# A change to a kernel

A Trainium2 kernel in Tile for eight cores. Each change is traced through the code before it is run; then its result is given, and at the end why.

## The inputs

From the reference program:

~~~python
D_MODEL = 1024
BATCH = 1
SEQ = 256
DEPTH = 2
HEAD_DIM = 64
ATT_WIDTH = D_MODEL // 2
ATT_HEADS = ATT_WIDTH // HEAD_DIM
SG_WIDTH = D_MODEL // 4
SG_GROUPS = 4
SG_GROUP_DIM = SG_WIDTH // SG_GROUPS
CONV_WIDTH = D_MODEL // 4
MIX_WIDTH = ATT_WIDTH + SG_WIDTH + CONV_WIDTH
Q_OFF = 0
K_OFF = Q_OFF + ATT_WIDTH
V_OFF = K_OFF + ATT_WIDTH
SGU_OFF = V_OFF + ATT_WIDTH
SGV_OFF = SGU_OFF + SG_WIDTH
CA_OFF = SGV_OFF + SG_WIDTH
CG_OFF = CA_OFF + CONV_WIDTH
IN_COLS = CG_OFF + CONV_WIDTH
MOBA_BLOCK = 256
MOBA_TOPK = 3
Q_CHUNK = 128
SG_CHUNK = 128
CONV_TAPS = 31
ROPE_THETA = 10000.0
N_EXPERTS = 16
N_EXPERT_GROUPS = 4
EXPERTS_PER_GROUP = N_EXPERTS // N_EXPERT_GROUPS
TOP_K = 2
D_EXPERT = D_MODEL // 2
LN_EPS = 1e-5
NEG = -1e30
DEEPNORM_ALPHA = (2.0 * DEPTH) ** 0.25
DEEPNORM_BETA = (8.0 * DEPTH) ** -0.25
kernel_name = "hymba_moba_gmlp_conformer_grouped_moe"
_drawn_inputs = setup_float32
def setup_float32(seed: int = 0) -> dict:
    key = jax.random.key(0)
    ks = jax.random.split(key, 24)
    f32 = jnp.float32
    nrm = lambda k, shape, sc: jax.random.normal(k, shape, f32) * sc
    gain = lambda k, shape: 1.0 + 0.02 * jax.random.normal(k, shape, f32)
    return {
        "x": jax.random.normal(ks[0], (BATCH, SEQ, D_MODEL), f32),
        "ln_in_g": gain(ks[1], (D_MODEL,)),
        "ln_in_b": nrm(ks[2], (D_MODEL,), 0.02),
        "w_in": nrm(ks[3], (DEPTH, D_MODEL, IN_COLS), D_MODEL ** -0.5),
        "w_out": nrm(ks[4], (DEPTH, MIX_WIDTH, D_MODEL), MIX_WIDTH ** -0.5 * DEEPNORM_BETA),
        "sg_ln_g": gain(ks[5], (DEPTH, SG_WIDTH)),
        "sg_ln_b": nrm(ks[6], (DEPTH, SG_WIDTH), 0.02),
        "sg_w": nrm(ks[7], (DEPTH, SG_GROUPS, SG_CHUNK, SG_CHUNK), SG_CHUNK ** -0.5),
        "sg_b": gain(ks[8], (DEPTH, SG_GROUPS, SG_CHUNK)),
        "conv_w": nrm(ks[9], (DEPTH, CONV_TAPS, CONV_WIDTH), CONV_TAPS ** -0.5),
        "conv_b": nrm(ks[10], (DEPTH, CONV_WIDTH), 0.02),
        "conv_ln_g": gain(ks[11], (DEPTH, CONV_WIDTH)),
        "conv_ln_b": nrm(ks[12], (DEPTH, CONV_WIDTH), 0.02),
        "ln_mix_g": gain(ks[13], (DEPTH, D_MODEL)),
        "ln_mix_b": nrm(ks[14], (DEPTH, D_MODEL), 0.02),
        "w_router": nrm(ks[15], (D_MODEL, N_EXPERTS), D_MODEL ** -0.5),
        "router_bias": nrm(ks[16], (N_EXPERTS,), 0.01),
        "w_gate": nrm(ks[17], (DEPTH, N_EXPERTS, D_MODEL, D_EXPERT), D_MODEL ** -0.5),
        "w_up": nrm(ks[18], (DEPTH, N_EXPERTS, D_MODEL, D_EXPERT), D_MODEL ** -0.5),
        "w_down": nrm(ks[19], (DEPTH, N_EXPERTS, D_EXPERT, D_MODEL), D_EXPERT ** -0.5 * DEEPNORM_BETA),
        "ln_ffn_g": gain(ks[20], (DEPTH, D_MODEL)),
        "ln_ffn_b": nrm(ks[21], (DEPTH, D_MODEL), 0.02),
    }
def setup_float32(seed=0):
    import zlib
    import numpy as np
    out = dict(_drawn_inputs(seed))
    spreads = {}
    factors = {'sg_ln_g': 14.596,
     'sg_ln_b': 17.202,
     'sg_b': 4.627,
     'conv_b': 3.012,
     'conv_ln_g': 4.413,
     'conv_ln_b': 8.0}
    for name, (base, spread) in spreads.items():
        noise = np.random.default_rng([zlib.crc32(name.encode()), seed]).standard_normal(out[name].shape)
        drawn = base * np.exp(spread * noise) if base else spread * noise
        out[name] = __import__('jax').numpy.asarray(drawn.astype(out[name].dtype))
    for name, factor in factors.items():
        out[name] = (out[name] * factor).astype(out[name].dtype)
    return out
def setup_inputs():
    return {k: jnp.asarray(v).astype(jnp.bfloat16) for k, v in setup_float32(0).items()}
~~~

## The kernel

This version passes the check below.

~~~python
import numpy as np
import ml_dtypes
from concourse import mybir
import concourse.bass as bass
BF = mybir.dt.bfloat16
F32 = mybir.dt.float32
I32 = mybir.dt.int32
ALU = mybir.AluOpType
ACTF = mybir.ActivationFunctionType
AX = mybir.AxisListType
GROUPS = [list(range(8))]
ALL = ("core_a", "core_b", "hbm")
ALPHA = float((2.0 * 2) ** 0.25)
EPS = 1e-5
C_GELU = 0.7978845608028654
def input_shard_spec():
    return {
        "x": (None, ALL, None),
        "sg_w": (None, None, ("core_b", "hbm"), None),
        "sg_b": (None, None, ("core_b", "hbm")),
        "w_gate": (None, ALL, None, None),
        "w_up": (None, ALL, None, None),
        "w_down": (None, ALL, None, None),
    }
def _consts():
    bf = ml_dtypes.bfloat16
    ident = np.eye(128, dtype=np.float32)
    ones = np.ones((128, 128), np.float32)
    q = np.arange(128)
    tri = (q[:, None] < q[None, :]).astype(np.float32)
    iota = np.tile(np.arange(1, 129, dtype=np.float32)[None, :], (128, 1))
    cmask = np.where(q[None, :] <= q[:, None], 0.0, -1e30).astype(np.float32)
    cb = np.concatenate([ident, ones / 1024.0, ones / 256.0, ones, cmask, tri, iota], axis=1).astype(bf)
    inv = 10000.0 ** (-np.arange(32, dtype=np.float32) / 32)
    ang = np.arange(256, dtype=np.float32)[:, None] * inv[None, :]
    cos = np.cos(ang).T
    sin = np.sin(ang).T
    c64 = np.concatenate([cos, cos], 0)
    s64 = np.concatenate([-sin, sin], 0)
    rope = np.concatenate(
        [np.concatenate([c64 * 0.125, c64], 0), np.concatenate([s64 * 0.125, s64], 0)], axis=1
    ).astype(np.float32)
    pid, t, hf, c, r, p = np.ogrid[:8, :32, :2, :2, :4, :16]
    m = (c == pid // 4) & (32 * r + 16 * hf + p <= 32 * (pid % 4) + t)
    return cb, rope, m.reshape(256, 256).astype(np.float32).astype(bf)
def kernel(tc, ins, outs):
    nc = tc.nc
    cb_np, rope_np, tril_np = _consts()
    cb_d = nc.inline_tensor(cb_np, name="k_cb")
    rope_d = nc.inline_tensor(rope_np, name="k_rope")
    tril_d = nc.inline_tensor(tril_np, name="k_tril")
    pid = nc.partition_id()
    with (
        tc.sbuf_pool(name="cst", bufs=1) as cp,
        tc.sbuf_pool(name="wts", bufs=1) as wp,
        tc.sbuf_pool(name="act", bufs=1) as ap,
        tc.sbuf_pool(name="tmp", bufs=1) as tp,
        tc.psum_pool(name="ps", bufs=8) as pp,
        tc.manual_schedule(engines={mybir.EngineType.Activation, mybir.EngineType.PE, mybir.EngineType.DVE}),
    ):
        V, S, G, T = nc.vector, nc.scalar, nc.gpsimd, nc.tensor
        def ps(shape, dt=F32):
            return pp.tile(shape, dt, name="ps", tag="ps")
        DEP = mybir.DependencyInfo(mybir.DependencyClass.Sync, mybir.DependencyReason.DATA)
        def load(out, in_, after=None):
            d = nc.sync.dma_start(out=out, in_=in_)
            if after is not None:
                tc.add_manual_dep(d.ins, after.ins.name, DEP, reason="load behind send")
            return d
        x_sb = ap.tile([32, 1024], BF, name="x_sb", tag="ot")
        load(x_sb[:], ins["x"][0])
        cb = cp.tile([128, 896], BF, name="cb")
        load(cb[:], cb_d[:, :])
        ident, o1024, o256, ones, cmask, tri, iota = (cb[:, i * 128 : (i + 1) * 128] for i in range(7))
        pa0 = cp.tile([16, 128], BF, name="pa0")
        load(pa0[0:8, :], ins["ln_in_g"][:].rearrange("(r c) -> r c", c=128))
        load(pa0[8:16, :], ins["ln_in_b"][:].rearrange("(r c) -> r c", c=128))
        pb = cp.tile([124, 128], BF, name="pb")
        locs = {}
        def load_loc(l, parts, after=None):
            if l not in locs:
                locs[l] = wp.tile([128, 8, 1024], BF, name=f"loc{l}", tag="loc")
            w = ins["w_in"][l].rearrange("(k p) c -> p k c", p=128)
            for i in parts:
                load(locs[l][:, :, i * 256 : (i + 1) * 256], w[:, :, 1536 + i * 256 : 1792 + i * 256], after)
        def load_qkv(l, after=None):
            w = ins["w_in"][l].rearrange("(k p) c -> p k c", p=128)
            qk = wp.tile([128, 8, 2, 64], BF, name=f"qk{l}", tag="qk")
            load(qk[:, :, 0, :], w[:, :, bass.ds(pid * 64, 64)], after)
            load(qk[:, :, 1, :], w[:, :, bass.ds(pid * 64 + 512, 64)], after)
            qs = wp.tile([128, 8, 2, 64], BF, name=f"qs{l}", tag="qs")
            G.tensor_copy(qs[:, :, :, 0:32], qk[:, :, :, 32:64])
            G.tensor_copy(qs[:, :, :, 32:64], qk[:, :, :, 0:32])
            v = wp.tile([128, 8, 2, 64], BF, name=f"wv{l}", tag="wv")
            return qk, qs, v
        def load_v(l, v, after=None):
            w = ins["w_in"][l].rearrange("(k p) c -> p k c", p=128)
            load(v[:, :, 0, :], w[:, :, bass.ds(pid * 64 + 1024, 64)], after)
            G.tensor_copy(v[:, :, 1, :], v[:, :, 0, :])
        wos = {}
        def load_out(l, parts, after=None):
            if l not in wos:
                wos[l] = wp.tile([128, 8, 1024], BF, name=f"wo{l}", tag="wo")
            w = ins["w_out"][l].rearrange("(k p) c -> p k c", p=128)
            for i in parts:
                load(wos[l][:, 2 * i : 2 * i + 2, :], w[:, 2 * i : 2 * i + 2, :], after)
        moe = {}
        def load_exp(l, nm, e, after=None):
            key = {"g": "w_gate", "u": "w_up", "d": "w_down"}[nm]
            shp = [128, 4, 1024] if nm == "d" else [128, 8, 512]
            w = wp.tile(shp, BF, name=f"w{nm}{l}{e}", tag=f"wd{e}" if nm == "d" else f"w{nm}{l}{e}")
            src = ins[key][l, e].rearrange("(k p) f -> p k f", p=128)
            n = shp[1] // 2
            for i in range(2):
                load(w[:, i * n : (i + 1) * n, :], src[:, i * n : (i + 1) * n, :], after)
            moe[(l, nm, e)] = w
        load_loc(0, (2, 3, 1))
        load(pb[:], ins["conv_w"][:, :, :].flatten().rearrange("(r c) -> r c", c=128))
        qkv = load_qkv(0)
        paA = cp.tile([8, 128], BF, name="paA")
        paB = cp.tile([76, 128], BF, name="paB")
        rw = cp.tile([1, 272], BF, name="rw")
        wr_b = cp.tile([128, 8, 16], BF, name="wr_b")
        sgw = ap.tile([32, 2, 4, 128], BF, name="sgw", tag="fr1")
        tril = cp.tile([32, 256], BF, name="tril")
        rope = cp.tile([128, 2, 256], F32, name="rope")
        off = {}
        r = 0
        for n in ("sg_ln_g", "sg_ln_b", "conv_ln_g", "conv_ln_b", "conv_b", "ln_mix_g", "ln_mix_b", "ln_ffn_g", "ln_ffn_b"):
            off[n] = r
            r += 16 if n.startswith("ln") else 4
        nrow = r
        def load_rows(names, tr):
            for n in names:
                m = 16 if n.startswith("ln") else 4
                o = off[n]
                dst = paA[o : o + m, :] if o < 8 else paB[o - 8 : o - 8 + m, :]
                load(dst, ins[n][:, :].flatten().rearrange("(r c) -> r c", c=128), tr)
        epst = cp.tile([128, 2], F32, name="epst")
        G.memset(epst[:, 0:1], EPS)
        G.memset(epst[:, 1:2], 4 * EPS)
        S.preload_act_table_set("natural_log_exp_and_others")
        def bcast(apx, n):
            return apx.unsqueeze(1).to_broadcast([128, n, apx.shape[-1]])
        class Norm:
            def __init__(self, z, n, ones_ap, gb, nm, eps=0):
                self.z, self.n, self.o, self.nm, self.eps = z, n, ones_ap, nm, eps
                self.g, self.b = (a.unsqueeze(2).to_broadcast([128, n, 32]) for a in gb)
            def squares(self):
                self.zz = tp.tile([128, self.n, 2, 32], BF, name=f"zz{self.nm}")
                V.tensor_copy(self.zz[:, :, 0, :], self.z)
                S.activation(self.zz[:, :, 1, :], self.z, ACTF.Square)
            def sums(self):
                self.st = ps([128, 64])
                for k in range(self.n):
                    T.matmul(self.st[:], self.o, self.zz[:, k].rearrange("p a t -> p (a t)"), start=(k == 0), stop=(k == self.n - 1))
            def rstd(self):
                self.var = tp.tile([128, 32], F32, name=f"var{self.nm}")
                S.activation(self.var[:], self.st[:, 0:32], ACTF.Square)
                V.tensor_tensor(self.var[:], self.st[:, 32:64], self.var[:], op=ALU.subtract)
                S.activation(self.var[:], self.var[:], ACTF.Ln, bias=epst[:, self.eps : self.eps + 1])
                S.activation(self.var[:], self.var[:], ACTF.Exp, scale=-0.5)
            def center(self):
                self.d = tp.tile([128, self.n, 32], F32, name=f"d{self.nm}")
                V.tensor_tensor(self.d[:], self.z, bcast(self.st[:, 0:32], self.n), op=ALU.subtract)
                V.tensor_tensor(self.d[:], self.d[:], self.g, op=ALU.mult)
            def scale(self):
                V.tensor_tensor(self.d[:], self.d[:], bcast(self.var[:], self.n), op=ALU.mult)
            def shift(self, out, eng=None):
                (eng or V).tensor_tensor(out, self.d[:], self.b, op=ALU.add)
        def coll(dst, dst_ap, src_ap, **kw):
            with tc.collective(replica_groups=GROUPS, shared_outs=[dst[:]], sems=1) as cc:
                inc = cc.remote_dma_broadcast_einops(dst_ap, src_ap, remote_sem=cc.sems[0], **kw)
                cc.wait_inc(cc.sems[0], inc, acquire=[dst[:]])
                return cc.last_trigger
        def split(dst_hi, dst_lo, src):
            V.tensor_copy(dst_hi, src)
            V.tensor_tensor(dst_lo, src, dst_hi, op=ALU.subtract)
        pT0 = cp.tile([128, 16], F32, name="pT0")
        tx = ps([128, 8, 32], BF)
        for k in range(8):
            T.transpose(tx[:, k, :], x_sb[:, k * 128 : (k + 1) * 128], ident[0:32, 0:32])
        h_own = ap.tile([128, 8, 32], F32, name="h_own0", tag="h_own")
        hb = ap.tile([128, 8, 32], BF, name="hb0", tag="hb")
        xz = ap.tile([128, 8, 32], F32, name="xz", tag="z")
        V.tensor_copy(xz[:], tx[:])
        ln = Norm(xz[:], 8, o1024, (pT0[:, 0:8], pT0[:, 8:16]), "8")
        ln.squares()
        ln.sums()
        t = ps([128, 16], BF)
        T.transpose(t[:], pa0[:], ident[0:16, 0:16])
        V.tensor_copy(pT0[:], t[:])
        ln.rstd()
        ln.center()
        ln.scale()
        ln.shift(hb[:])
        ln.shift(h_own[:])
        S.preload_act_table_set("exp_and_others")
        cwT = cp.tile([128, 124], F32, name="cwT")
        t = ps([128, 124], BF)
        T.transpose(t[:], pb[:], ident[0:124, 0:124])
        V.tensor_scalar(cwT[:], t[:], 0.5, None, op0=ALU.mult)
        def taps(l, h):
            return cwT[:, l * 62 : (l + 1) * 62].rearrange("p (j h) -> p h j", h=2)[:, h]
        def diag_pool(dg, l, h, step):
            for j in range(0, 31, step):
                m = min(step, 31 - j)
                G.tensor_tensor(
                    dg[:, h, j : j + m, :],
                    ident.unsqueeze(1).to_broadcast([128, m, 128]),
                    taps(l, h)[:, j : j + m].unsqueeze(2).to_broadcast([128, m, 128]),
                    op=ALU.mult,
                )
        def diag_dve(dg, l, h):
            for j in range(31):
                V.tensor_scalar(dg[:, h, j, :], ident, taps(l, h)[:, j : j + 1], None, op0=ALU.mult)
        diag = wp.tile([128, 2, 31, 128], BF, name="dg0", tag="dg")
        pT = cp.tile([128, 96], F32, name="pT")
        wrg = cp.tile([128, 2, 8, 16], F32, name="wrg")
        gwb = cp.tile([32, 4, 16], F32, name="gwb")
        rbias = cp.tile([32, 16], F32, name="rbias")
        wsT = cp.tile([128, 2, 4, 2, 32], BF, name="wsT")
        nident = cp.tile([32, 32], F32, name="nident")
        def prm(name, l, n=8):
            return pT[:, off[name] + n * l : off[name] + n * l + n]
        def prepare_rows(pa, o, n):
            t = ps([128, 96], BF)
            T.transpose(t[:, 0:n], pa[:], ident[0:n, 0:n])
            V.tensor_copy(pT[:, o : o + n], t[:, 0:n])
        def prepare_mixer():
            sgm = ap.tile([32, 8, 256], BF, name="sgm", tag="fs")
            sgv = sgw[:].rearrange("t l g (r h p) -> t (l g) h r p", h=2, p=16)
            for h in range(2):
                for c in range(2):
                    o = h * 128 + c * 64
                    G.tensor_tensor(
                        sgm[:, :, o : o + 64].rearrange("t a (r p) -> t a r p", p=16),
                        sgv[:, :, h],
                        tril[:, o : o + 64].rearrange("t (r p) -> t r p", p=16).unsqueeze(1).to_broadcast([32, 8, 4, 16]),
                        op=ALU.mult,
                    )
            t = ps([128, 16, 32], BF)
            for a in range(8):
                for h in range(2):
                    T.transpose(t[:, a * 2 + h, :], sgm[:, a, h * 128 : (h + 1) * 128], ident[0:32, 0:32])
            S.activation(wsT[:], t[:].rearrange("p (l g h) t -> p l g h t", l=2, g=4), ACTF.Copy)
        def prepare_router():
            onef = cp.tile([128, 32], F32, name="onef")
            G.memset(onef[:], 1.0)
            G.tensor_scalar(nident[:], ident[0:32, 0:32], -1.0, None, op0=ALU.mult)
            wsum = cp.tile([128, 4, 16], F32, name="wsum")
            wrx = tp.tile([128, 8, 16], F32, name="wrx")
            for l in range(2):
                V.tensor_tensor(wrg[:, l], wr_b[:], prm("ln_mix_g", l).unsqueeze(2).to_broadcast([128, 8, 16]), op=ALU.mult)
                V.tensor_reduce(wsum[:, l, :], wrg[:, l].rearrange("p k e -> p e k"), axis=AX.X, op=ALU.add)
                V.tensor_tensor(wrx[:], wr_b[:], prm("ln_mix_b", l).unsqueeze(2).to_broadcast([128, 8, 16]), op=ALU.mult)
                V.tensor_reduce(wsum[:, 2 + l, :], wrx[:].rearrange("p k e -> p e k"), axis=AX.X, op=ALU.add)
            t = ps([32, 80])
            T.matmul(t[:, 0:64], onef[:], wsum[:].rearrange("p a e -> p (a e)"), start=True, stop=True)
            T.matmul(t[:, 64:80], ones[0:1, 0:32], rw[:, 0:16], start=True, stop=True)
            V.tensor_copy(gwb[:].rearrange("p a e -> p (a e)"), t[:, 0:64])
            V.tensor_scalar(rbias[:], t[:, 64:80], 0.5, None, op0=ALU.add)
        Hp = cp.tile([128, 8, 8, 32], BF, name="Hp")
        gr = cp.tile([128, 9, 2, 2, 32], BF, name="gr")
        G.memset(gr[:, 0], 0.0)
        def gather_h(hb):
            return coll(Hp, Hp[:].rearrange("p r k t -> p r (k t)"), hb[:].rearrange("p k t -> p (k t)"), repeat="R p f -> S p R f")
        for l in range(2):
            tr = gather_h(hb)
            if l == 0:
                load_v(0, qkv[2], tr)
                load(rope[:], rope_d[:, :].rearrange("p (a t) -> p a t", a=2), tr)
                load_rows(("sg_ln_g", "sg_ln_b"), tr)
            else:
                load_out(1, (2, 3), tr)
            qk, qs, wv = qkv
            loc = locs[l]
            hl = ap.tile([128, 8, 2, 32], BF, name="hl", tag="hl")
            S.activation(hl[:, :, 0, :], h_own[:], ACTF.Copy)
            V.tensor_tensor(hl[:, :, 1, :], h_own[:], hb[:], op=ALU.subtract)
            if l == 0:
                diag_pool(diag, 0, 0, 8)
                diag_dve(diag, 0, 1)
            def own_cols(base, n):
                p = ps([128, n, 2, 32])
                for m in range(n):
                    for k in range(8):
                        T.matmul(p[:, m].rearrange("p a t -> p (a t)"), loc[:, k, base + m * 128 : base + (m + 1) * 128], hl[:, k].rearrange("p a t -> p (a t)"), start=(k == 0), stop=(k == 7))
                return p
            def join(nm, p, n):
                o = ap.tile([128, n, 32], F32, name=nm, tag=nm)
                V.tensor_copy(o[:], p[:, :, 1, :])
                V.tensor_tensor(o[:], o[:], p[:, :, 0, :], op=ALU.add)
                return o
            def gelu_inner(nm, x):
                o = ap.tile([128, 2, 32], F32, name=nm, tag=nm)
                S.activation(o[:], x[:], ACTF.Square)
                V.tensor_scalar(o[:], o[:], 0.044715, 1.0, op0=ALU.mult, op1=ALU.add)
                V.tensor_tensor(o[:], o[:], x[:], op=ALU.mult)
                return o
            pga = own_cols(512, 4)
            pvv = own_cols(256, 2)
            ga_ = join("ga_", pga, 4)
            tg = ap.tile([128, 2, 32], F32, name="tg", tag="tg")
            S.activation(tg[:], ga_[:, 2:4, :], ACTF.Tanh, scale=0.5)
            glu = ap.tile([128, 2, 32], F32, name="glu", tag="glu")
            V.scalar_tensor_tensor(glu[:], tg[:], 1.0, ga_[:, 0:2, :], op0=ALU.add, op1=ALU.mult)
            gs_ = ap.tile([128, 2, 2, 32], BF, name="gs_", tag="gs_")
            split(gs_[:, :, 0, :], gs_[:, :, 1, :], glu[:])
            tr = coll(gr, gr[:, 1:9].rearrange("p r a b t -> p r (a b t)"), gs_[:].rearrange("p a b t -> p (a b t)"), repeat="R p f -> S p R f")
            if l == 0:
                load_loc(0, (0,), tr)
                load(wr_b[:], ins["w_router"][:, :].rearrange("(k p) e -> p k e", p=128), tr)
                load(rw[:, 0:16], ins["router_bias"][:].unsqueeze(0), tr)
                load(sgw[:], ins["sg_w"][:, :, :, :].rearrange("l g t s -> t l g s"), tr)
                load(tril[:], tril_d[bass.ds(pid * 32, 32), :], tr)
                load_rows(("conv_ln_g", "conv_ln_b", "conv_b", "ln_mix_g", "ln_mix_b", "ln_ffn_g", "ln_ffn_b"), tr)
                load(rw[:, 16:272], ins["sg_b"][:, :, :].flatten().unsqueeze(0), tr)
            else:
                load_out(1, (0, 1), tr)
            vv = join("vv", pvv, 2)
            gsv = gelu_inner("gsv", vv)
            S.activation(gsv[:], gsv[:], ACTF.Tanh, scale=C_GELU)
            S.preload_act_table_set("natural_log_exp_and_others")
            gv = ap.tile([128, 2, 32], F32, name="gv", tag="gv")
            V.scalar_tensor_tensor(gv[:], gsv[:], 1.0, vv[:], op0=ALU.add, op1=ALU.mult)
            pqk = ps([128, 2, 256])
            for s_, w_ in ((0, qk), (1, qs)):
                for k in range(8):
                    T.matmul(pqk[:, s_, :], w_[:, k].rearrange("p a c -> p (a c)"), Hp[:, :, k, :], start=(k == 0), stop=(k == 7))
            pv = ps([128, 256])
            for k in range(8):
                T.matmul(pv[:], wv[:, k].rearrange("p a c -> p (a c)"), Hp[:, :, k, :], start=(k == 0), stop=(k == 7))
            puu = own_cols(0, 2)
            if l == 0:
                prepare_rows(paA, 0, 8)
            lnv = Norm(gv[:], 2, o256, (prm("sg_ln_g", l, 2), prm("sg_ln_b", l, 2)), "v", eps=1)
            lnv.squares()
            lnv.sums()
            rt = ap.tile([128, 2, 256], F32, name="rt", tag="rt")
            V.tensor_tensor(rt[:], pqk[:], rope[:], op=ALU.mult)
            vT = ap.tile([128, 256], BF, name="vT", tag="vT")
            S.activation(vT[:], pv[:], ACTF.Copy)
            qT = ap.tile([64, 256], BF, name="qT", tag="qT")
            kT = ap.tile([64, 256], BF, name="kT", tag="kT")
            V.tensor_tensor(qT[:], rt[0:64, 0, :], rt[0:64, 1, :], op=ALU.add)
            V.tensor_tensor(kT[:], rt[64:128, 0, :], rt[64:128, 1, :], op=ALU.add)
            lnv.rstd()
            lnv.center()
            if l == 0:
                prepare_rows(paB, 8, nrow - 8)
            sc = ps([128, 384])
            T.matmul(sc[:, 0:128], ident, cmask, start=True, stop=False)
            T.matmul(sc[:, 0:128], qT[:, 0:128], kT[:, 0:128], start=False, stop=True)
            T.matmul(sc[:, 256:384], ident, cmask, start=True, stop=False)
            T.matmul(sc[:, 256:384], qT[:, 128:256], kT[:, 128:256], start=False, stop=True)
            T.matmul(sc[:, 128:256], qT[:, 128:256], kT[:, 0:128], start=True, stop=True)
            lnv.scale()
            vn = ap.tile([128, 2, 32], F32, name="vn", tag="vn")
            lnv.shift(vn[:])
            vhl = ap.tile([128, 2, 2, 32], BF, name="vhl", tag="vhl")
            split(vhl[:, 0], vhl[:, 1], vn[:])
            gw = ap.tile([128, 2, 2, 64], BF, name="gw", tag="gw")
            G.tensor_copy(gw[:, :, :, 32:64], gs_[:])
            V.tensor_copy(gw[:, :, :, 0:32], gr[:, bass.ds(pid, 1)].rearrange("p o a b t -> p (o a) b t"))
            nm = tp.tile([128, 2], F32, name="nm")
            V.tensor_reduce(nm[:, 0:1], sc[:, 0:128], axis=AX.X, op=ALU.max, negate=True)
            V.tensor_reduce(nm[:, 1:2], sc[:, 128:384], axis=AX.X, op=ALU.max, negate=True)
            cv = ps([128, 2, 2, 32])
            def conv(h):
                for j in range(31):
                    T.matmul(cv[:, h], diag[:, h, j, :], gw[:, h, :, 2 + j : 34 + j], start=(j == 0), stop=(j == 30))
            conv(0)
            pvt = ps([128, 2, 128], BF)
            for a in range(2):
                T.transpose(pvt[:, a, :], vT[:, a * 128 : (a + 1) * 128], ident)
            vtp = ps([32, 2, 256], BF)
            for a in range(2):
                for h in range(2):
                    T.transpose(vtp[:, a, h * 128 : (h + 1) * 128], vhl[:, a, h, :], ident)
            conv(1)
            P = ap.tile([128, 384], BF, name="P", tag="P")
            sm = tp.tile([128, 2], F32, name="sm")
            S.activation(P[:, 0:128], sc[:, 0:128], ACTF.Exp, bias=nm[:, 0:1], accum_out=sm[:, 0:1])
            S.activation(P[:, 128:384], sc[:, 128:384], ACTF.Exp, bias=nm[:, 1:2], accum_out=sm[:, 1:2])
            vh = ap.tile([32, 2, 256], BF, name="vh", tag="vh")
            V.tensor_copy(vh[:], vtp[:])
            if l == 0:
                prepare_router()
            va = ap.tile([128, 2, 2, 256], BF, name="va", tag="fr0")
            tr = coll(va, va[:].rearrange("p h a c -> p h (a c)"), vh[:].rearrange("p a c -> p (a c)"), repeat="R (h p) f -> S (R p) h f", sizes={"h": 2, "p": 16})
            vd = ap.tile([128, 2, 128], BF, name="vd", tag="vd")
            S.activation(vd[:], pvt[:], ACTF.Copy)
            if l == 0:
                load_out(0, (2, 3), tr)
            else:
                load_exp(1, "g", 0, tr)
            uu = join("uu", puu, 2)
            gsu = gelu_inner("gsu", uu)
            S.activation(gsu[:], gsu[:], ACTF.Exp, scale=-2.0 * C_GELU)
            rc = tp.tile([128, 2], F32, name="rc")
            V.reciprocal(rc[:], sm[:])
            V.tensor_scalar(P[:, 0:128], P[:, 0:128], rc[:, 0:1], None, op0=ALU.mult)
            V.tensor_scalar(P[:, 128:384], P[:, 128:384], rc[:, 1:2], None, op0=ALU.mult)
            V.tensor_scalar(gsu[:], gsu[:], 1.0, None, op0=ALU.add)
            V.reciprocal(gsu[:], gsu[:])
            V.tensor_tensor(gsu[:], gsu[:], uu[:], op=ALU.mult)
            if l == 0:
                prepare_mixer()
            zc = ap.tile([128, 2, 32], F32, name="zc", tag="zc")
            V.tensor_tensor(zc[:], cv[:, :, 0, :], prm("conv_b", l, 2).unsqueeze(2).to_broadcast([128, 2, 32]), op=ALU.add)
            V.tensor_tensor(zc[:], cv[:, :, 1, :], zc[:], op=ALU.add)
            lnc = Norm(zc[:], 2, o256, (prm("conv_ln_g", l, 2), prm("conv_ln_b", l, 2)), "c")
            lnc.squares()
            ptp = ps([128, 384], BF)
            for i in range(3):
                T.transpose(ptp[:, i * 128 : (i + 1) * 128], P[:, i * 128 : (i + 1) * 128], ident)
            lnc.sums()
            PT = ap.tile([128, 384], BF, name="PT", tag="PT")
            V.tensor_copy(PT[:], ptp[:])
            yp = ps([128, 256])
            T.matmul(yp[:, 0:128], vd[:, 0, :], PT[:, 0:128], start=True, stop=True)
            T.matmul(yp[:, 128:256], vd[:, 0, :], PT[:, 128:256], start=True, stop=False)
            T.matmul(yp[:, 128:256], vd[:, 1, :], PT[:, 256:384], start=False, stop=True)
            ya = ap.tile([128, 8, 32], BF, name="ya", tag="ya")
            S.activation(ya[:].rearrange("p s t -> p (s t)"), yp[:], ACTF.Copy)
            yr = ap.tile([128, 8, 32], BF, name="yr", tag="yr")
            tr = coll(yr, yr[:], ya[:], rearrange="R p S f -> S p R f")
            if l == 0:
                load_out(0, (0, 1), tr)
                load_exp(0, "g", 0, tr)
                load_exp(0, "u", 0, tr)
                load_exp(0, "g", 1, tr)
                load_exp(0, "u", 1, tr)
            else:
                load_exp(1, "u", 0, tr)
                load_exp(1, "g", 1, tr)
                load_exp(1, "u", 1, tr)
            yh = ap.tile([128, 4, 2, 32], BF, name="yh", tag="yh")
            lnc.rstd()
            lnc.center()
            lnc.scale()
            hc = ap.tile([128, 2, 32], F32, name="hc", tag="hc")
            lnc.shift(hc[:])
            th = ap.tile([128, 2, 32], F32, name="th", tag="th")
            S.activation(th[:], hc[:], ACTF.Exp, scale=-1.0)
            V.tensor_scalar(th[:], th[:], 1.0, None, op0=ALU.add)
            V.reciprocal(th[:], th[:])
            V.tensor_tensor(th[:], th[:], hc[:], op=ALU.mult)
            split(yh[:, 2:4, 0, :], yh[:, 2:4, 1, :], th[:])
            ysf = ap.tile([128, 2, 32], F32, name="ysf", tag="ysf")
            pm = [ps([128, 32]) for _ in range(2)]
            for g in range(4):
                o = pm[g // 2][(g % 2) * 64 : (g % 2) * 64 + 64, :]
                T.matmul(o, ones[0:1, 0:64], rw[:, 16 + l * 128 + g * 32 : 48 + l * 128 + g * 32], start=True, stop=False)
                for i in range(4):
                    T.matmul(o, va[:, i // 2, i % 2, g * 64 : (g + 1) * 64], wsT[:, l, g, i // 2, :], start=False, stop=(i == 3))
            for h in range(2):
                V.tensor_tensor(ysf[:, h, :], pm[h][:], gsu[:, h, :], op=ALU.mult)
            split(yh[:, 0:2, 0, :], yh[:, 0:2, 1, :], ysf[:])
            wo = wos[l]
            mx = ps([128, 8, 2, 32])
            yt = ap.tile([128, 4, 32], BF, name="yt", tag="yt")
            yrv = yr[:].rearrange("p (i b) t -> p i b t", b=2)
            V.tensor_copy(yt[0:64], yrv[0:64, :, 0, :])
            V.tensor_copy(yt[64:128], yrv[64:128, :, 1, :])
            for i in (2, 3):
                for d in range(8):
                    T.matmul(mx[:, d].rearrange("p a t -> p (a t)"), wo[:, 4 + i, d * 128 : (d + 1) * 128], yh[:, i].rearrange("p a t -> p (a t)"), start=(i == 2 and d == 0), stop=False, skip_group_check=True)
            for d in range(8):
                for i in range(4):
                    T.matmul(mx[:, d, 0, :], wo[:, i, d * 128 : (d + 1) * 128], yt[:, i, :], start=False, stop=False, skip_group_check=True)
            for i in (0, 1):
                for d in range(8):
                    T.matmul(mx[:, d].rearrange("p a t -> p (a t)"), wo[:, 4 + i, d * 128 : (d + 1) * 128], yh[:, i].rearrange("p a t -> p (a t)"), start=False, stop=(i == 1 and d == 7), skip_group_check=True)
            z = ap.tile([128, 8, 32], F32, name="z", tag="z")
            V.scalar_tensor_tensor(z[:], h_own[:], ALPHA, mx[:, :, 0, :], op0=ALU.mult, op1=ALU.add)
            V.tensor_tensor(z[:], z[:], mx[:, :, 1, :], op=ALU.add)
            h_mid = ap.tile([128, 8, 32], F32, name="h_mid", tag="h_mid")
            hmb = ap.tile([128, 8, 32], BF, name="hmb", tag="hb")
            ln = Norm(z[:], 8, o1024, (prm("ln_mix_g", l), prm("ln_mix_b", l)), "8")
            ln.squares()
            ln.sums()
            pr = ps([32, 16])
            for k in range(8):
                T.matmul(pr[:], z[:, k, :], wrg[:, l, k, :], start=(k == 0), stop=(k == 7))
            ln.rstd()
            S.preload_act_table_set("exp_and_others")
            ln.center()
            junk = tp.tile([32, 32], F32, name="junk")
            mt = tp.tile([32, 2], F32, name="mt")
            V.scalar_tensor_tensor(junk[:], ln.st[0:32, 0:32], 1.0, ident[0:32, 0:32], op0=ALU.mult, op1=ALU.mult, accum_out=mt[:, 0:1])
            lg = tp.tile([32, 16], F32, name="lg")
            V.scalar_tensor_tensor(lg[:], gwb[:, l, :], mt[:, 0:1], pr[:], op0=ALU.mult, op1=ALU.subtract)
            def half(h):
                a, o = slice(4 * h, 4 * h + 4), htm[:, 512 * h : 512 * h + 512]
                V.tensor_tensor(ln.d[:, a], ln.d[:, a], bcast(ln.var[:], 4), op=ALU.mult)
                V.tensor_tensor(hmb[:, a], ln.d[:, a], ln.b[:, a], op=ALU.add)
                t_ = ps([32, 512], BF)
                for k in range(4):
                    T.transpose(t_[:, k * 128 : (k + 1) * 128], hmb[:, 4 * h + k, :], ident)
                return o, t_
            htm = ap.tile([32, 1040], BF, name="htm", tag="htm")
            h0 = half(0)
            V.scalar_tensor_tensor(junk[:], ln.var[0:32, :], 1.0, nident[:], op0=ALU.mult, op1=ALU.mult, accum_out=mt[:, 1:2])
            h1 = half(1)
            V.scalar_tensor_tensor(lg[:], lg[:], mt[:, 1:2], gwb[:, 2 + l, :], op0=ALU.mult, op1=ALU.add)
            sg = tp.tile([32, 16], F32, name="sg")
            S.activation(sg[:], lg[:], ACTF.Tanh, scale=0.5)
            bi = tp.tile([32, 16], F32, name="bi")
            V.scalar_tensor_tensor(bi[:], sg[:], 0.5, rbias[:], op0=ALU.mult, op1=ALU.add)
            for o, t_ in (h0, h1):
                S.activation(o, t_[:], ACTF.Copy)
            V.tensor_scalar(sg[:], sg[:], 0.5, 0.5, op0=ALU.mult, op1=ALU.add)
            b4 = bi[:].rearrange("p (g e) -> p g e", e=4)
            pr6 = tp.tile([32, 4, 6], F32, name="pr6")
            b22 = bi[:].rearrange("p (g a b) -> p g a b", a=2, b=2)
            V.tensor_tensor(pr6[:, :, 0:2], b4[:, :, 0:2], b4[:, :, 2:4], op=ALU.add)
            V.tensor_tensor(pr6[:, :, 2:4], b22[:, :, :, 0], b22[:, :, :, 1], op=ALU.add)
            V.tensor_tensor(pr6[:, :, 4:5], b4[:, :, 0:1], b4[:, :, 3:4], op=ALU.add)
            V.tensor_tensor(pr6[:, :, 5:6], b4[:, :, 1:2], b4[:, :, 2:3], op=ALU.add)
            gs = tp.tile([32, 4], F32, name="gs")
            V.tensor_reduce(gs[:], pr6[:], axis=AX.X, op=ALU.max)
            gm = tp.tile([32, 1], F32, name="gm")
            V.tensor_reduce(gm[:], gs[:], axis=AX.X, op=ALU.max)
            pen = tp.tile([32, 4], F32, name="pen")
            V.tensor_scalar(pen[:], gs[:], gm[:], -1e9, op0=ALU.is_lt, op1=ALU.mult)
            mb = tp.tile([32, 16], F32, name="mb")
            V.tensor_tensor(mb[:].rearrange("p (g e) -> p g e", e=4), b4, pen[:].unsqueeze(2).to_broadcast([32, 4, 4]), op=ALU.add)
            m8 = tp.tile([32, 8], F32, name="m8")
            V.max(out=m8[:], in_=mb[:])
            ga = tp.tile([32, 16], F32, name="ga")
            gsum = tp.tile([32, 1], F32, name="gsum")
            V.scalar_tensor_tensor(ga[:], mb[:], m8[:, 1:2], sg[:], op0=ALU.is_ge, op1=ALU.mult, accum_out=gsum[:])
            V.reciprocal(gsum[:], gsum[:])
            V.tensor_scalar(htm[:, 1024:1040], ga[:], gsum[:], 0.5, op0=ALU.mult, op1=ALU.mult)
            Ht = ap.tile([128, 2, 1040], BF, name="Ht", tag="Ht")
            tr = coll(Ht, Ht[:], htm[:], repeat="R (h p) f -> S (R p) h f", sizes={"h": 2, "p": 16})
            if l == 0:
                load_exp(0, "d", 0, tr)
                load_exp(0, "d", 1, tr)
                load_loc(1, (1, 0, 2, 3), tr)
                qkv = load_qkv(1, tr)
                load_v(1, qkv[2], tr)
            else:
                load_exp(1, "d", 0, tr)
                load_exp(1, "d", 1, tr)
            ln.shift(h_mid[:])
            gall = Ht[:, :, bass.ds(pid * 2 + 1024, 2)]
            mk = tp.tile([128, 2, 2], BF, name="mk")
            V.tensor_scalar(mk[:], gall, 0.0, None, op0=ALU.not_equal)
            gsel = tp.tile([128, 2, 2], F32, name="gsel")
            V.tensor_copy(gsel[:], gall)
            pp_ = ps([128, 2, 2])
            T.matmul(pp_[:].rearrange("p c e -> p (c e)"), tri, mk[:].rearrange("p c e -> p (c e)"), start=True, stop=False, skip_group_check=True)
            T.matmul(pp_[:, 1, :], ones, mk[:, 0, :], start=False, stop=True, skip_group_check=True)
            pos = tp.tile([128, 4], F32, name="pos")
            V.scalar_tensor_tensor(pos[:], pp_[:].rearrange("p c e -> p (c e)"), 1.0, mk[:].rearrange("p c e -> p (c e)"), op0=ALU.add, op1=ALU.mult)
            pcnt = ps([1, 2])
            T.matmul(pcnt[:], ones[:, 0:1], mk[:, 0, :], start=True, stop=False)
            T.matmul(pcnt[:], ones[:, 0:1], mk[:, 1, :], start=False, stop=True)
            cnt = tp.tile([1, 1], I32, name="cnt")
            def gather(p):
                ps_ = pos
                if p:
                    ps_ = tp.tile([128, 4], F32, name="posp")
                    V.tensor_scalar(ps_[:], pos[:], -64.0 * p, None, op0=ALU.add)
                Sl = ap.tile([128, 2, 2, 64], BF, name="Sl", tag=f"Sl{min(p, 1)}")
                V.tensor_tensor(
                    Sl[:].rearrange("p c e s -> p (c e) s"),
                    iota[:, 0:64].unsqueeze(1).to_broadcast([128, 4, 64]),
                    ps_[:].unsqueeze(2).to_broadcast([128, 4, 64]),
                    op=ALU.is_equal,
                )
                if p == 0:
                    V.tensor_reduce(cnt[:], pcnt[:], axis=AX.X, op=ALU.max)
                X = ap.tile([128, 8, 128], BF, name="X", tag=f"X{min(p, 1)}")
                for hf in range(2):
                    pX = ps([128, 4, 128])
                    for k in range(4):
                        for c in range(2):
                            T.matmul(pX[:, k, :], Ht[:, c, (hf * 4 + k) * 128 : (hf * 4 + k + 1) * 128], Sl[:, c].rearrange("p e s -> p (e s)"), start=(c == 0), stop=(c == 1))
                    if hf == 0:
                        V.tensor_copy(X[:, 0:4, :], pX[:])
                    else:
                        S.activation(X[:, 4:8, :], pX[:], ACTF.Copy)
                return Sl, X
            fs = ap.tile([128, 8, 8, 32], BF, name="fs", tag="fs")
            def experts(npass, first):
                po = [None] * 4
                for p in range(npass):
                    Sl, X = first if p == 0 else gather(p)
                    acts = ap.tile([128, 2, 4, 64], BF, name="acts", tag="acts")
                    Sg = ap.tile([128, 2, 2, 64], BF, name="Sg", tag="Sg")
                    V.tensor_tensor(
                        Sg[:].rearrange("p c e s -> p (c e) s"),
                        Sl[:].rearrange("p c e s -> p (c e) s"),
                        gsel[:].rearrange("p c e -> p (c e)").unsqueeze(2).to_broadcast([128, 4, 64]),
                        op=ALU.mult,
                    )
                    for e in range(2):
                        pg, pu = (ps([128, 4, 64]) for _ in range(2))
                        for q_, w_ in ((pg, moe[(l, "g", e)]), (pu, moe[(l, "u", e)])):
                            for m in range(4):
                                for k in range(8):
                                    T.matmul(q_[:, m, :], w_[:, k, m * 128 : (m + 1) * 128], X[:, k, e * 64 : (e + 1) * 64], start=(k == 0), stop=(k == 7))
                        tt = tp.tile([128, 4, 64], F32, name="tt")
                        S.activation(tt[:], pg[:], ACTF.Tanh, scale=0.5)
                        V.scalar_tensor_tensor(tt[:], tt[:], 1.0, pg[:], op0=ALU.add, op1=ALU.mult)
                        V.tensor_tensor(acts[:, e], tt[:], pu[:], op=ALU.mult)
                    if p == npass - 1:
                        S.preload_act_table_set("natural_log_exp_and_others")
                    SgT = ap.tile([128, 256], BF, name="SgT", tag="SgT")
                    pst = ps([128, 2, 128], BF)
                    for c in range(2):
                        T.transpose(pst[:, c, :], Sg[:, c].rearrange("p e s -> p (e s)"), ident)
                    V.tensor_copy(SgT[:].rearrange("p (r c q) -> p c r q", c=2, q=16), pst[:].rearrange("p c (r q) -> p c r q", q=16))
                    Y = ap.tile([128, 1024], BF, name="Y", tag="rt")
                    for n in range(2):
                        pY = ps([128, 512])
                        for m in range(4):
                            for e in range(2):
                                T.matmul(pY[e * 64 : (e + 1) * 64, :], acts[:, e, m, :], moe[(l, "d", e)][:, m, n * 512 : (n + 1) * 512], start=(m == 0), stop=(m == 3))
                        if n == 0:
                            V.tensor_copy(Y[:, 0:512], pY[:])
                        else:
                            S.activation(Y[:, 512:1024], pY[:], ACTF.Copy)
                    for j in range(4):
                        if p == 0:
                            po[j] = ps([128, 2, 256])
                        for i in range(2):
                            dd = j * 2 + i
                            T.matmul(po[j][:, i, :], Y[:, dd * 128 : (dd + 1) * 128], SgT[:], start=(p == 0 and i == 0), stop=(p == npass - 1 and i == 1), skip_group_check=True)
                for j in range(4):
                    src = po[j][:].rearrange("p d (s t) -> p s d t", s=8)
                    if j % 2 == 0:
                        V.tensor_copy(fs[:, :, 2 * j : 2 * j + 2, :], src)
                    else:
                        S.activation(fs[:, :, 2 * j : 2 * j + 2, :], src, ACTF.Copy)
            first = gather(0)
            ET = mybir.EngineType
            nmax = nc.values_load(cnt[0:1, 0:1], engines=(ET.PE, ET.Activation, ET.DVE), min_val=0, max_val=256)
            with tc.If(nmax <= 64) as few:
                experts(1, first)
            with few.Else():
                with tc.If(nmax <= 128) as some:
                    experts(2, first)
                with some.Else():
                    experts(4, first)
            fr = ap.tile([128, 8, 256], BF, name="fr", tag="fr0")
            tr = coll(fr, fr[:], fs[:].rearrange("p s k t -> p s (k t)"), rearrange="R p S f -> S p R f")
            if l == 0:
                diag = wp.tile([128, 2, 31, 128], BF, name="dg1", tag="dg")
                diag_pool(diag, 1, 0, 4)
                diag_pool(diag, 1, 1, 4)
            pf = ps([128, 8, 32])
            for r_ in range(8):
                T.matmul(pf[:].rearrange("p k t -> p (k t)"), ident, fr[:, r_, :], start=(r_ == 0), stop=(r_ == 7))
            z2 = ap.tile([128, 8, 32], F32, name="z2", tag="z")
            V.scalar_tensor_tensor(z2[:], h_mid[:], ALPHA, pf[:], op0=ALU.mult, op1=ALU.add)
            h_own = ap.tile([128, 8, 32], F32, name="h_own", tag="h_own")
            hb = ap.tile([128, 8, 32], BF, name="hb", tag="hb")
            ln = Norm(z2[:], 8, o1024, (prm("ln_ffn_g", l), prm("ln_ffn_b", l)), "8")
            ln.squares()
            ln.sums()
            ln.rstd()
            S.preload_act_table_set("exp_and_others")
            ln.center()
            ln.scale()
            ln.shift(hb[:])
            if l == 0:
                ln.shift(h_own[:])
        ot = ap.tile([32, 1024], BF, name="ot", tag="ot")
        for hf in range(2):
            pt = ps([32, 512], BF)
            for k in range(4):
                T.transpose(pt[:, k * 128 : (k + 1) * 128], hb[:, hf * 4 + k, :], ident)
            if hf == 0:
                V.tensor_copy(ot[:, 0:512], pt[:])
            else:
                S.activation(ot[:, 512:1024], pt[:], ACTF.Copy)
        og = wp.tile([32, 8, 1024], BF, name="og", tag="wo")
        coll(og, og[:], ot[:], repeat="R p f -> S p R f")
        nc.sync.dma_start(out=outs[0][0].rearrange("(r p) d -> p r d", p=32), in_=og[:])
~~~

## The check

Each version is built for the chip and then run in the instruction-level simulator with its race detector on. The run must end, and the outputs must be finite and agree with the reference within bounds. A version can fail by a data race, a semaphore race, a deadlock, NaN or inf, wrong values, a read of memory that it has not written, or a refusal by the build. The simulator fills memory that was never written with NaN and refuses most reads of bytes that still belong to an earlier tile. Tile gives a tile its slot at its first write; tiles of one tag take their slots in the order in which the code first writes them, while other ready work may be reordered; a deadlock over slots is found when the kernel is built. The race detector takes semaphore waits and drains, with what follows from them, as order. Queue order serves between TensorE's matmuls and transposes, except in the row-tile case below; on another engine it does not order a compute instruction's write after an earlier compute instruction's read, whatever the distance. It also counts as data races, when nothing orders them, two engines on one PSUM bank and 32-partition quadrant, reads included; two matmuls from different row tiles of one tiling mode into one bank and quadrant; and two Pool instructions in which different Q7 cores both read or both write the same 16 partitions, the cores being counted from each operand's start partition. A wait on an engine's compute instruction covers its earlier compute instructions. Most reads of SBUF or PSUM bytes last written under another tensor's name are refused, padding included.

## Change 1, to the kernel above

~~~diff
--- before.py
+++ after.py
@@ -89,14 +89,16 @@
             load(qk[:, :, 0, :], w[:, :, bass.ds(pid * 64, 64)], after)
             load(qk[:, :, 1, :], w[:, :, bass.ds(pid * 64 + 512, 64)], after)
             qs = wp.tile([128, 8, 2, 64], BF, name=f"qs{l}", tag="qs")
-            G.tensor_copy(qs[:, :, :, 0:32], qk[:, :, :, 32:64])
-            G.tensor_copy(qs[:, :, :, 32:64], qk[:, :, :, 0:32])
+            if l == 1:
+                G.tensor_copy(qs[:, :, :, 0:32], qk[:, :, :, 32:64])
+                G.tensor_copy(qs[:, :, :, 32:64], qk[:, :, :, 0:32])
             v = wp.tile([128, 8, 2, 64], BF, name=f"wv{l}", tag="wv")
             return qk, qs, v
         def load_v(l, v, after=None):
             w = ins["w_in"][l].rearrange("(k p) c -> p k c", p=128)
             load(v[:, :, 0, :], w[:, :, bass.ds(pid * 64 + 1024, 64)], after)
-            G.tensor_copy(v[:, :, 1, :], v[:, :, 0, :])
+            if l == 1:
+                G.tensor_copy(v[:, :, 1, :], v[:, :, 0, :])
         wos = {}
         def load_out(l, parts, after=None):
             if l not in wos:
@@ -116,7 +118,6 @@
             moe[(l, nm, e)] = w
         load_loc(0, (2, 3, 1))
         load(pb[:], ins["conv_w"][:, :, :].flatten().rearrange("(r c) -> r c", c=128))
-        qkv = load_qkv(0)
         paA = cp.tile([8, 128], BF, name="paA")
         paB = cp.tile([76, 128], BF, name="paB")
         rw = cp.tile([1, 272], BF, name="rw")
@@ -136,6 +137,12 @@
                 o = off[n]
                 dst = paA[o : o + m, :] if o < 8 else paB[o - 8 : o - 8 + m, :]
                 load(dst, ins[n][:, :].flatten().rearrange("(r c) -> r c", c=128), tr)
+        load_rows(("sg_ln_g", "sg_ln_b", "conv_ln_g", "conv_ln_b", "conv_b", "ln_mix_g", "ln_mix_b", "ln_ffn_g", "ln_ffn_b"), None)
+        load(wr_b[:], ins["w_router"][:, :].rearrange("(k p) e -> p k e", p=128))
+        load(rw[:, 0:16], ins["router_bias"][:].unsqueeze(0))
+        qkv = load_qkv(0)
+        load_v(0, qkv[2])
+        load(rope[:], rope_d[:, :].rearrange("p (a t) -> p a t", a=2))
         epst = cp.tile([128, 2], F32, name="epst")
         G.memset(epst[:, 0:1], EPS)
         G.memset(epst[:, 1:2], 4 * EPS)
@@ -197,9 +204,6 @@
         ln.shift(h_own[:])
         S.preload_act_table_set("exp_and_others")
         cwT = cp.tile([128, 124], F32, name="cwT")
-        t = ps([128, 124], BF)
-        T.transpose(t[:], pb[:], ident[0:124, 0:124])
-        V.tensor_scalar(cwT[:], t[:], 0.5, None, op0=ALU.mult)
         def taps(l, h):
             return cwT[:, l * 62 : (l + 1) * 62].rearrange("p (j h) -> p h j", h=2)[:, h]
         def diag_pool(dg, l, h, step):
@@ -267,11 +271,7 @@
             return coll(Hp, Hp[:].rearrange("p r k t -> p r (k t)"), hb[:].rearrange("p k t -> p (k t)"), repeat="R p f -> S p R f")
         for l in range(2):
             tr = gather_h(hb)
-            if l == 0:
-                load_v(0, qkv[2], tr)
-                load(rope[:], rope_d[:, :].rearrange("p (a t) -> p a t", a=2), tr)
-                load_rows(("sg_ln_g", "sg_ln_b"), tr)
-            else:
+            if l == 1:
                 load_out(1, (2, 3), tr)
             qk, qs, wv = qkv
             loc = locs[l]
@@ -279,8 +279,12 @@
             S.activation(hl[:, :, 0, :], h_own[:], ACTF.Copy)
             V.tensor_tensor(hl[:, :, 1, :], h_own[:], hb[:], op=ALU.subtract)
             if l == 0:
-                diag_pool(diag, 0, 0, 8)
-                diag_dve(diag, 0, 1)
+                t = ps([128, 124], BF)
+                T.transpose(t[:], pb[:], ident[0:124, 0:124])
+                V.tensor_scalar(cwT[:], t[:], 0.5, None, op0=ALU.mult)
+                diag_pool(diag, 0, 0, 4)
+                S.activation(qs[:, :, :, 0:32], qk[:, :, :, 32:64], ACTF.Copy)
+                S.activation(qs[:, :, :, 32:64], qk[:, :, :, 0:32], ACTF.Copy)
             def own_cols(base, n):
                 p = ps([128, n, 2, 32])
                 for m in range(n):
@@ -309,13 +313,10 @@
             split(gs_[:, :, 0, :], gs_[:, :, 1, :], glu[:])
             tr = coll(gr, gr[:, 1:9].rearrange("p r a b t -> p r (a b t)"), gs_[:].rearrange("p a b t -> p (a b t)"), repeat="R p f -> S p R f")
             if l == 0:
-                load_loc(0, (0,), tr)
-                load(wr_b[:], ins["w_router"][:, :].rearrange("(k p) e -> p k e", p=128), tr)
-                load(rw[:, 0:16], ins["router_bias"][:].unsqueeze(0), tr)
                 load(sgw[:], ins["sg_w"][:, :, :, :].rearrange("l g t s -> t l g s"), tr)
                 load(tril[:], tril_d[bass.ds(pid * 32, 32), :], tr)
-                load_rows(("conv_ln_g", "conv_ln_b", "conv_b", "ln_mix_g", "ln_mix_b", "ln_ffn_g", "ln_ffn_b"), tr)
                 load(rw[:, 16:272], ins["sg_b"][:, :, :].flatten().unsqueeze(0), tr)
+                load_out(0, (2,), tr)
             else:
                 load_out(1, (0, 1), tr)
             vv = join("vv", pvv, 2)
@@ -324,6 +325,12 @@
             S.preload_act_table_set("natural_log_exp_and_others")
             gv = ap.tile([128, 2, 32], F32, name="gv", tag="gv")
             V.scalar_tensor_tensor(gv[:], gsv[:], 1.0, vv[:], op0=ALU.add, op1=ALU.mult)
+            if l == 0:
+                S.activation(wv[:, :, 1, :], wv[:, :, 0, :], ACTF.Copy)
+                prepare_rows(paA, 0, 8)
+                prepare_rows(paB, 8, nrow - 8)
+                diag_dve(diag, 0, 1)
+                prepare_router()
             pqk = ps([128, 2, 256])
             for s_, w_ in ((0, qk), (1, qs)):
                 for k in range(8):
@@ -331,9 +338,6 @@
             pv = ps([128, 256])
             for k in range(8):
                 T.matmul(pv[:], wv[:, k].rearrange("p a c -> p (a c)"), Hp[:, :, k, :], start=(k == 0), stop=(k == 7))
-            puu = own_cols(0, 2)
-            if l == 0:
-                prepare_rows(paA, 0, 8)
             lnv = Norm(gv[:], 2, o256, (prm("sg_ln_g", l, 2), prm("sg_ln_b", l, 2)), "v", eps=1)
             lnv.squares()
             lnv.sums()
@@ -347,8 +351,6 @@
             V.tensor_tensor(kT[:], rt[64:128, 0, :], rt[64:128, 1, :], op=ALU.add)
             lnv.rstd()
             lnv.center()
-            if l == 0:
-                prepare_rows(paB, 8, nrow - 8)
             sc = ps([128, 384])
             T.matmul(sc[:, 0:128], ident, cmask, start=True, stop=False)
             T.matmul(sc[:, 0:128], qT[:, 0:128], kT[:, 0:128], start=False, stop=True)
@@ -379,32 +381,26 @@
                 for h in range(2):
                     T.transpose(vtp[:, a, h * 128 : (h + 1) * 128], vhl[:, a, h, :], ident)
             conv(1)
+            puu = own_cols(0, 2)
             P = ap.tile([128, 384], BF, name="P", tag="P")
             sm = tp.tile([128, 2], F32, name="sm")
             S.activation(P[:, 0:128], sc[:, 0:128], ACTF.Exp, bias=nm[:, 0:1], accum_out=sm[:, 0:1])
             S.activation(P[:, 128:384], sc[:, 128:384], ACTF.Exp, bias=nm[:, 1:2], accum_out=sm[:, 1:2])
             vh = ap.tile([32, 2, 256], BF, name="vh", tag="vh")
             V.tensor_copy(vh[:], vtp[:])
-            if l == 0:
-                prepare_router()
             va = ap.tile([128, 2, 2, 256], BF, name="va", tag="fr0")
             tr = coll(va, va[:].rearrange("p h a c -> p h (a c)"), vh[:].rearrange("p a c -> p (a c)"), repeat="R (h p) f -> S (R p) h f", sizes={"h": 2, "p": 16})
             vd = ap.tile([128, 2, 128], BF, name="vd", tag="vd")
             S.activation(vd[:], pvt[:], ACTF.Copy)
             if l == 0:
-                load_out(0, (2, 3), tr)
+                load_out(0, (3,), tr)
+                load_loc(0, (0,), tr)
             else:
                 load_exp(1, "g", 0, tr)
-            uu = join("uu", puu, 2)
-            gsu = gelu_inner("gsu", uu)
-            S.activation(gsu[:], gsu[:], ACTF.Exp, scale=-2.0 * C_GELU)
             rc = tp.tile([128, 2], F32, name="rc")
             V.reciprocal(rc[:], sm[:])
             V.tensor_scalar(P[:, 0:128], P[:, 0:128], rc[:, 0:1], None, op0=ALU.mult)
             V.tensor_scalar(P[:, 128:384], P[:, 128:384], rc[:, 1:2], None, op0=ALU.mult)
-            V.tensor_scalar(gsu[:], gsu[:], 1.0, None, op0=ALU.add)
-            V.reciprocal(gsu[:], gsu[:])
-            V.tensor_tensor(gsu[:], gsu[:], uu[:], op=ALU.mult)
             if l == 0:
                 prepare_mixer()
             zc = ap.tile([128, 2, 32], F32, name="zc", tag="zc")
@@ -418,6 +414,9 @@
             lnc.sums()
             PT = ap.tile([128, 384], BF, name="PT", tag="PT")
             V.tensor_copy(PT[:], ptp[:])
+            uu = join("uu", puu, 2)
+            gsu = gelu_inner("gsu", uu)
+            S.activation(gsu[:], gsu[:], ACTF.Exp, scale=-2.0 * C_GELU)
             yp = ps([128, 256])
             T.matmul(yp[:, 0:128], vd[:, 0, :], PT[:, 0:128], start=True, stop=True)
             T.matmul(yp[:, 128:256], vd[:, 0, :], PT[:, 128:256], start=True, stop=False)
@@ -436,6 +435,9 @@
                 load_exp(1, "u", 0, tr)
                 load_exp(1, "g", 1, tr)
                 load_exp(1, "u", 1, tr)
+            V.tensor_scalar(gsu[:], gsu[:], 1.0, None, op0=ALU.add)
+            V.reciprocal(gsu[:], gsu[:])
+            V.tensor_tensor(gsu[:], gsu[:], uu[:], op=ALU.mult)
             yh = ap.tile([128, 4, 2, 32], BF, name="yh", tag="yh")
             lnc.rstd()
             lnc.center()
~~~

### Trace

1. The diff, in order.
- `load_qkv` and `load_v`: the Pool copies that fill `qs` and `v[:, :, 1, :]` run for l = 1 only.
- `load_rows` (all nine names), `wr_b`, `rw[:, 0:16]`, `load_qkv(0)`, `load_v(0, ...)` and `rope` move before the norm, with no `after`.
- The `pb` transpose and the `cwT` write move into layer 0, after `hl`. `diag_pool` takes step 4, and two ScalarE copies fill `qs`.
- After the `gr` collective, `load_loc(0, (0,), tr)` and the moved loads go; `load_out(0, (2,), tr)` is added.
- After `gv`: a ScalarE copy of `wv`, both `prepare_rows`, `diag_dve` and `prepare_router`.
- `puu = own_cols(0, 2)` moves from before `lnv` to after `conv(1)`.
- After the `va` collective: `load_out(0, (3,), tr)`, then `load_loc(0, (0,), tr)`.
- `uu`, `gsu` and the Exp move behind `PT`; the last three `gsu` operations move behind the `yr` collective.

2. `qs` in layer 0. Are its bytes written before the swapped projection? `S.activation(qs[:, :, :, 0:32], qk[:, :, :, 32:64], ACTF.Copy)` and its twin cover columns 0 to 63 of both halves. They are traced after both `qk` loads and before `T.matmul(pqk[:, s_, :], w_[:, k]...)`. ScalarE may read and write SBUF bf16. The Trainium skill on ScalarE lists copy as a filler function in every table set, so the active set does not matter. The gap closes.

3. `wv` in layer 0. `load_v(0, qkv[2])` writes plane 0, and `S.activation(wv[:, :, 1, :], wv[:, :, 0, :], ACTF.Copy)` writes plane 1. The read `T.matmul(pv[:], wv[:, k]...)` follows in code. The planes are disjoint within one tile. Closed.

4. `cwT`. Its readers are `diag_pool(diag, 0, 0, 4)` and `diag_dve(diag, 0, 1)`, plus the layer 1 diagonals. All are traced after `V.tensor_scalar(cwT[:], t[:], 0.5, ...)`. With step 4, j runs 0, 4, ..., 28 with m = 4, ..., 4, 3, so 31 taps are covered. `conv(0)` reads half 0 and `conv(1)` half 1, both later. Closed.

5. Parameter rows. `off` is filled by its loop before the new `load_rows` call. The names give four-row blocks at 0, 4, 8, 12, 16 and sixteen-row blocks at 20, 36, 52, 68, ending at 84. `paA` takes rows 0 to 7 and `paB` the other 76, so both are whole. Both `prepare_rows` calls precede `prm("sg_ln_g", ...)` and `prepare_router`, which reads `ln_mix_g` and `ln_mix_b`. `prepare_router` also reads `wr_b` and `rw[:, 0:16]`, loaded earlier; it writes `rbias`, `gwb` and `wrg` well before the router uses them. `rw[:, 16:272]` stays behind the `gr` collective and ahead of `pm`. Closed.

6. PSUM slots. Can the later `puu` exhaust eight buffers under a fixed PE order? Counting from `pqk` as 0: `pv` 1, `lnv.st` 2, `sc` 3, `cv` 4, `pvt` 5, `vtp` 6, `puu` 7. When `puu` is first written, `pqk`, `pv` and `lnv.st` have had their last readers traced (`rt`, `vT`, `center`). The live tiles are `sc`, `cv`, `pvt`, `vtp` and `puu`: five. In layer 0 the mixer's `t`, `lnc.st` and `ptp` follow; `sc` and `vtp` are already read by the Exp pair and `vh`, and `pvt` by `vd`. `yp`, the two `pm` tiles and `mx` come after `zc` has read `cv` and `uu` has read `puu`. No wait depends on something behind it. Closed; no slot cycle.

7. The `loc` weights for `puu`. `own_cols(0, 2)` reads `loc[:, k, base + m * 128 : base + (m + 1) * 128]`: with base 0, m = 0 reads columns 0 to 127 and m = 1 reads 128 to 255, for k = 0 through 7. Which load writes columns 0 to 255? `load_loc` writes `i * 256 : (i + 1) * 256`, so part i = 0 does.

The early call `load_loc(0, (2, 3, 1))` writes columns 512 to 767, 768 to 1023 and 256 to 511 only. The old part-0 load, traced behind the `gr` collective before `puu`, is deleted. The replacement `load_loc(0, (0,), tr)` stands after `S.activation(vd[:], pvt[:], ACTF.Copy)`, hence after `puu = own_cols(0, 2)` in code.

Could the load still run first? Dependencies come from the order of tracing. The matmul read is traced before the DMA write, so the pair is a write after a read and the DMA is made to wait for those matmuls. The load also carries a dependency on `tr`, the last trigger of the `va` collective, whose source `vh` comes from `vtp`. By that write after a read, the sixteen `puu` matmuls of layer 0 run before the load may land.

8. What those matmuls see. `locs[0]` is the first tile of tag `loc` in a bufs=1 pool, so no earlier tile of that tag owned the bytes, and nothing in the program has written columns 0 to 255 of it. These bytes hold the simulator's NaN fill. The first trip, m = 0, k = 0, multiplies a NaN stationary operand by `hl[:, 0]`; the middle and last trips do the same. All of `puu` becomes NaN.

9. Where it spreads. `uu = join("uu", puu, 2)` carries NaN into `gsu`, then `ysf[:, h, :] = pm * gsu`, `yh[:, 0:2]`, `mx`, `z` and `ln.st`. The norm's ones-matrix product spreads it over all 128 partitions. No operation on that path masks it before `hmb` and the router. In layer 1, `load_loc(1, (1, 0, 2, 3), tr)` runs in full before its `puu`, so only layer 0 starts the fault, but `h_own` is already spoiled.

10. Remaining places. `load_out(0, (2,), tr)`, `(3,)` and `(0, 1)` together write all of `wo` rows before `mx`, so those bytes are whole. The `gsu` chain keeps its DVE and ScalarE order and ends before `V.tensor_tensor(ysf[:, h, :], pm[h][:], gsu[:, h, :], ...)`. No race shows on the load of part 0, since the traced write-after-read orders it.

11. Weighing. One fault is certain on every schedule: layer 0's `puu` consumes columns 0 to 255 of `loc` before the line that loads them. The root is a read of never-written SBUF, and because such memory is filled with NaN rather than owned by an earlier tile, the expected symptom is NaN at `puu` and onward. A report naming the unwritten read itself is the nearest alternative. Nothing else found competes with it.

Verdict before the run: it produces NaN or inf (chance of passing: 2 in 100).

### Result

The version read memory that it had not written, or went out of bounds.

~~~text
concourse.bass_interp.WorkerFailure: Worker process crashed during simulation: 1 (exit code 1), 2 (exit code 1), 3 (exit code 1), 4 (exit code 1), 5 (exit code 1), 6 (exit code 1), 7 (exit code 1), 8 (exit code 1)
Worker 1 raised RuntimeError: Attempt to read data for sbuf tensor loc0_126 (id: 10) accessed memory that's uninitialized
(The other workers' errors are in this exception's `raised`, and on stderr.)
~~~

## Trying a fix

Step 7 found this fault: `loc0` in the message (`loc0_126`, uninitialized, on worker 1) is `locs[0]`, whose columns 0 to 255 `own_cols(0, 2)` reads. The repair must put part 0 ahead of `puu`; behind the `gr` trigger it stays a delayed load and `puu` stays late.

~~~diff
--- before.py
+++ after.py
@@ -317,4 +317,5 @@
                 load(tril[:], tril_d[bass.ds(pid * 32, 32), :], tr)
                 load(rw[:, 16:272], ins["sg_b"][:, :, :].flatten().unsqueeze(0), tr)
+                load_loc(0, (0,), tr)
                 load_out(0, (2,), tr)
             else:
@@ -395,5 +396,4 @@
             if l == 0:
                 load_out(0, (3,), tr)
-                load_loc(0, (0,), tr)
             else:
                 load_exp(1, "g", 0, tr)
~~~

With part 0 traced before `puu`, all 1024 columns of `locs[0]` are written, and the matmuls wait for that DMA. The `gr` trigger depends only on `pga`, read from columns 512 to 1023, so no wait cycle arises. No tile or PSUM slot is added. The remaining risk is a second fault that the stopped run hid, such as in the moved router preparation or the late `gsu`; the recount of those orders shows none. Chance of passing: 90 in 100.

The patched version passed the check.

The run confirms that the fault was `puu` reading the part 0 columns ahead of their load; the patched version was not run on a chip. The patch cures it, at the cost of the part 0 load's place behind the `va` trigger; `puu` could instead move behind that load. "depends only on `pga`" is false: `pga` itself needs `hl`, and the PE order puts the `pb` transpose ahead. No wait cycle was reported.

## Why change 1 failed

The rule comes from Tile's dependency tracking: accesses are ordered as traced, so a read traced ahead of its load gets no wait on it. In the passing kernel the load stood behind the `gr` collective, ahead of its reader. The result on a chip would be wrong too: by the code, the projection would use whatever those bytes held instead of `w_in`. Not run.

The trace in hindsight. The trace found the right cause but the wrong symptom: its verdict expected NaN, while the message reports a refused uninitialized read.

Step 7 decided the cause, and its column ranges and sixteen matmuls recount correctly.

Step 8 is false where it has the trips multiply a NaN operand and says "All of `puu` becomes NaN": the simulator stopped at the read, so no such product was formed. Step 9's spread of NaN from `uu` through `gsu` and `ysf` to a spoiled `h_own` falls with it: the run ended before that. Step 11's "expected symptom is NaN at `puu` and onward" is false likewise; the right report is the unwritten read, which that step named as the nearest alternative.

The patched version passed once the load was traced above `puu`, so no second fault was hidden from this check.

To carry over. When a load or one of its readers is moved in a Tile kernel, check for each range of bytes read that the write of it is traced above its first reader. A read of never-written SBUF may be reported as such, as here, rather than as NaN.
